# A change to a kernel

A Trainium2 kernel in Tile. Each change is traced through the code before it is run; then its result is given, and at the end why.

## The inputs

From the reference program:

~~~python
D_MODEL = 1024
BATCH = 1
SEQ = 512
DEPTH = 1
DEC_BATCH = 8
DEC_SEQ = 1
PAST_LEN = 4096
PAGE_SIZE = 128
MIX_WIDTH = D_MODEL
N_HEADS = 8
QK_NOPE = 64
QK_ROPE = 32
V_DIM = 64
MLA_WIDTH = N_HEADS * V_DIM
Q_RANK = D_MODEL // 4
KV_RANK = D_MODEL // 8
CHUNK = 128
N_CG = 8
CG_WIDTH = MIX_WIDTH - MLA_WIDTH
CG_DIM = CG_WIDTH // N_CG
D_FF = 2816
CONV_W = 3
PLE_DIM = 256
ROPE_THETA = 10000.0
EPS = 1e-6
Q_BLOCK = 128
SCALE = (QK_NOPE + QK_ROPE) ** -0.5
OFF_KV = Q_RANK
OFF_KR = Q_RANK + KV_RANK
OFF_U = OFF_KR + QK_ROPE
OFF_V = OFF_U + CG_WIDTH
IN_WIDTH = OFF_V + CG_WIDTH
kernel_name = 'hybrid_mla_chunkmlp_convffn_ple_step'
~~~

The reference program's inputs, by name, type and shape:

~~~text
x_prompt: float32 [1, 512, 1024]
x_sample: float32 [8, 1, 1024]
cache_ckv: float32 [1, 320, 128, 128]
cache_krope: float32 [1, 320, 128, 32]
state_conv: float32 [1, 8, 2, 5632]
page_table: int32 [8, 32]
p_prompt: float32 [1, 1, 512, 256]
p_sample: float32 [1, 8, 1, 256]
attn_norm_w: float32 [1, 1024]
w_in: float32 [1, 1024, 1440]
q_norm_w: float32 [1, 256]
w_uq: float32 [1, 256, 768]
q_nope_norm_w: float32 [1, 64]
q_rope_norm_w: float32 [1, 32]
kv_norm_w: float32 [1, 128]
k_rope_norm_w: float32 [1, 32]
w_uk: float32 [1, 128, 8, 64]
k_nope_norm_w: float32 [1, 64]
w_uv: float32 [1, 128, 8, 64]
w_s: float32 [1, 8, 128, 128]
b_s: float32 [1, 8, 128]
w_o: float32 [1, 1024, 1024]
ffn_norm_w: float32 [1, 1024]
w_ff_in: float32 [1, 1024, 5632]
conv_w: float32 [1, 3, 5632]
conv_b: float32 [1, 5632]
w_ff_out: float32 [1, 2816, 1024]
ple_norm_w: float32 [1, 1024]
w_ple_gate: float32 [1, 1024, 1024]
w_ple_proj: float32 [1, 256, 1024]
ple_post_norm_w: float32 [1, 1024]
~~~

## The kernel

This version passes the check below. Parts that the changes do not touch are left out, as marked.

~~~python
from contextlib import ExitStack
import concourse.bass as bass
import concourse.tile as tile
from concourse import mybir
from concourse._compat import with_exitstack
F32 = mybir.dt.float32
F32R = mybir.dt.float32r
BF16 = mybir.dt.bfloat16
I32 = mybir.dt.int32
U32 = mybir.dt.uint32
AF = mybir.ActivationFunctionType
ALU = mybir.AluOpType
AX = mybir.AxisListType
PSUM = bass.MemoryType.PSUM
D = 1024
T = 512
B = 8
NT = T + B
HT = NT // 2
DN = 64
DR = 32
DQ = DN + DR
R = 128
NPG = 32
NPOOL = 320
PAGE = 128
CGW = 512
NFF = 22
SCALE = float(DQ) ** -0.5
EPS = 1e-6
NCONST = 1389
NEARLY = 685
NEG = -1.0e30
NU = 20
NW = 9
NWR = 3
NG = 10
NAT = 8
KRQ = 4
SGS = (59, 60, 62, 63)
EF = 3
PF = 2
@with_exitstack
def trunk_step(ctx: ExitStack, tc: tile.TileContext, I, O):
    nc = tc.nc
    cp = ctx.enter_context(tc.tile_pool(name="cp", bufs=1))
    up = ctx.enter_context(tc.tile_pool(name="up", bufs=1))
    pmm = ctx.enter_context(tc.tile_pool(name="pmm", bufs=3, space=PSUM))
    pms = ctx.enter_context(tc.tile_pool(name="pms", bufs=2, space=PSUM))
    uid = [0]
    def nm(s):
        uid[0] += 1
        return f"{s}_{uid[0]}"
    def U(dt=F32):
        return up.tile([128, 1040], dt, tag="U", name=nm("u"), bufs=NU)
    def W(dt=F32):
        return up.tile([128, 1024], dt, tag="W", name=nm("w"), bufs=NW)
    def WR(dt=F32):
        return up.tile([128, 1024], dt, tag="WR", name=nm("wr"), bufs=NWR)
    def G(dt=F32):
        return up.tile([128, 520], dt, tag="G", name=nm("g"), bufs=NG)
    def A(dt=F32):
        return up.tile([128, 520], dt, tag="A", name=nm("a"), bufs=NAT)
    def Q(dt=F32):
        return up.tile([128, 512], dt, tag="sq", name=nm("sq"), bufs=3)
    def S(w=16, dt=F32):
        return up.tile([128, w], dt, tag=f"s{w}", name=nm("s"), bufs=10 if w == 16 else 1)
    def const(shape, dt, name):
        return cp.tile(shape, dt, tag=name, name=name)
    def mm():
        return pmm.tile([128, 2, 512], F32, tag="mm", name=nm("mm"))
    def ms():
        return pms.tile([128, 512], F32, tag="ms", name=nm("ms"))
    def u3(t, a, b):
        return t[:, 0:a * b].rearrange("p (a b) -> p a b", a=a)
    def pair(n, dt=F32):
        return [u3(U(dt), 2, NT) for _ in range(n)]
    g_at = const([128, 8], F32, "g_at")
    nc.sync.dma_start(g_at, I["g_at"])
    cst = const([128, NCONST], F32, "cst")
    off = [0]
    def take(n):
        off[0] += n
        return cst[:, off[0] - n:off[0]]
    g_ff, g_pl, g_po, g_q = take(8), take(8), take(8), take(2)
    g_kv, g_kr, g_qr = take(128), take(32), take(32)
    pid = take(1)
    g_qn, g_kn = take(1), take(1)
    rope_t = take(320).rearrange("p (t f) -> p t f", t=5)
    ident = take(128)
    sel = take(8)
    sel_last = take(8)
    assert off[0] == NEARLY
    trilT = take(128)
    maskf = take(128)
    cw = take(176).rearrange("p (m k) -> p m k", k=4)
    row8 = take(272)
    gqk8 = row8[:8, 0:128].rearrange("p (a d) -> p a d", a=2)
    ws8 = row8[:8, 128:144].rearrange("p (a d) -> p a d", a=2)
    eye8 = row8[:8, 144:272].rearrange("p (a d) -> p a d", a=2)
    ones = const([128, 128], F32, "ones")
    nc.vector.memset(ones, 1.0)
    inv_n = const([128, 3], F32, "inv_n")
    for i, n in enumerate((256, 128, 32)):
        nc.vector.memset(inv_n[:, i:i + 1], 1.0 / n)
    def sub(dl, src, dh, eng="v"):
        return (nc.vector if eng == "v" else nc.gpsimd).tensor_sub(dl, src, dh.bitcast(F32))
    def split(dh, dl, src, scale=None, h="a", l="v"):
        if h == "a":
            if scale is None:
                nc.scalar.copy(dh, src)
            else:
                nc.scalar.activation(dh, src, AF.Copy, scale=scale)
        else:
            nc.vector.tensor_copy(dh, src)
        if scale is None:
            sub(dl, src, dh, l)
        else:
            nc.vector.scalar_tensor_tensor(dl, src, scale, dh.bitcast(F32), op0=ALU.mult, op1=ALU.subtract)
    def mm3(out, lh, ll, rh, rl, start, stop):
        nc.tensor.matmul(out, lh, rh, start=start, stop=False)
        nc.tensor.matmul(out, lh, rl, start=False, stop=False)
        return nc.tensor.matmul(out, ll, rh, start=False, stop=stop)
    def mm_cols(out, lhsT, rhs, start=True, stop=True):
        for q in range(0, 128, 32):
            r = nc.tensor.matmul(out[q:q + 32], lhsT[:, q:q + 32], rhs, start=start, stop=stop, tile_position=(0, q))
        return r
    def newton(out, var, y0, t):
        nc.vector.scalar_tensor_tensor(t, var, -0.5, t, op0=ALU.mult, op1=ALU.mult)
        nc.vector.scalar_tensor_tensor(out, t, 1.5, y0, op0=ALU.add, op1=ALU.mult)
    def rsqrt_big(out, var, y0, t):
        nc.scalar.activation(y0, var, AF.Ln)
        nc.scalar.activation(y0, y0, AF.Exp, scale=-0.5)
        nc.scalar.activation(t, y0, AF.Square)
        newton(out, var, y0, t)
    def rsqrt_small(out, var, y, t):
        nc.vector.tensor_scalar(y.bitcast(I32), var.bitcast(I32), 1, None, op0=ALU.arith_shift_right)
        nc.vector.tensor_scalar(y.bitcast(I32), y.bitcast(I32), -1.0, float(0x5F3759DF), op0=ALU.mult, op1=ALU.add)
        for i in range(3):
            nc.vector.tensor_mul(t, y, y)
            newton(out if i == 2 else y, var, y, t)
    wunits = []
    wraw = []
    wsrc = {}
    wtiles = []
    def wq_add(src, w, l="v", scale=None, tile_=W, parts=1):
        cuts = [(i * w // parts, (i + 1) * w // parts) for i in range(parts)]
        wunits.append((src, l, scale or [None] * parts, tile_, cuts))
        return len(wunits) - 1
    def wload(i):
        while len(wraw) <= i:
            src, _, _, _, cuts = wunits[len(wraw)]
            wraw.append(WR())
            for a, b in cuts if len(wraw) == 1 else [(0, cuts[-1][1])]:
                nc.sync.dma_start(wraw[-1][:, a:b], src[:, a:b])
    def wget(i, ahead=3):
        while len(wtiles) < min(i + 1 + ahead, len(wunits)):
            n = len(wtiles)
            wload(n)
            _, l, scale, tile_, cuts = wunits[n]
            wh, wl = tile_(F32R), tile_(F32R)
            for (a, b), sc in zip(cuts, scale):
                split(wh[:, a:b], wl[:, a:b], wraw[n][:, a:b], scale=sc, l=l)
            wsrc[n], wraw[n] = wraw[n], None
            wtiles.append((wh, wl))
        return wtiles[i]
    k_qkr = [wq_add(I["w_qkr"][j], 832, tile_=U, parts=1 if j else 2) for j in range(4)]
    k_uq = [wq_add(I["w_uq"][j], 768, scale=[g_q[:, i:i + 1] for i in range(2)], parts=2) for j in range(2)]
    k_u = [wq_add(I["w_u"][m], 1024) for m in range(4)]
    k_v = [wq_add(I["w_v"][j], 1024) for j in range(4)]
    class Norm:
        def __init__(self):
            self.acc = None
        def add(self, src):
            q = G()
            nc.scalar.activation(q, src, AF.Square)
            if self.acc is None:
                self.acc = q
            else:
                nc.vector.tensor_add(self.acc, self.acc, q)
        def finish(self, out):
            var, y0, t = G(), G(), G()
            for b in range(2):
                bs = slice(b * HT, (b + 1) * HT)
                ps = ms()
                nc.tensor.matmul(ps[:, 0:HT], ones, self.acc[:, bs], start=True, stop=True)
                nc.vector.tensor_scalar(var[:, bs], ps[:, 0:HT], 1.0 / D, EPS, op0=ALU.mult, op1=ALU.add)
            rsqrt_big(out, var, y0, t)
    nc.scalar.preload_act_table_set("natural_log_exp_and_others")
    TOK = [(0, 128), (128, 128), (256, 128), (384, 128), (512, 8)]
    ORD = (4, 0, 1, 2, 3)
    ps = ms()
    for i in range(7):
        nc.tensor.matmul(ps[:, 0:128], ones, ones, start=True, stop=True)
    xh, xl = [], []
    zps = [mm() for _ in range(2)]
    n0 = Norm()
    wz = []
    rstd_b = const([128, NT], F32, "rstd_b")
    rtok = const([128, 5], F32, "rtok")
    nc.gpsimd.memset(rtok, 1.0)
    xs = up.tile([128, 256], F32, tag="ss", name="xs", bufs=2).rearrange("p (k t) -> p k t", k=8)
    ps4 = mm()
    def z_mm(t, j):
        if t == 4:
            for i in range(2):
                k = 2 * j + i
                q = 32 * (k % 4)
                nc.tensor.matmul(ps4[q:q + 32, 0, 0:416], xs[:, k], u3(wsrc[k_qkr[j]], 2, 416)[:, i], start=k < 4, stop=k >= 4,
                                 tile_position=(0, q))
            return
        t0, n = TOK[t]
        sl = slice(t0, t0 + n)
        wh, wl = wz[j]
        for i in range(2):
            mm3(zps[t // 2][:n, t % 2, 0:416], xh[j][:, i, sl], xl[j][:, i, sl], u3(wh, 2, 416)[:, i], u3(wl, 2, 416)[:, i],
                j == 0 and i == 0, j == 3 and i == 1)
    xr = []
# ... lines 219 to 225 left out
    for j in range(4):
# ... lines 227 to 235 left out
        for i in range(2):
            n0.add(xr[j][i])
        xr[j] = None
        if j < 2:
# ... lines 240 to 242 left out
    def u_mm(m):
        wh, wl = wget(k_u[m], 1)
        wh, wl = u3(wh, 8, 128), u3(wl, 8, 128)
        ps = mm()
        for kt in range(8):
            j, i = kt // 2, kt % 2
            for b in range(2):
                bs = slice(b * HT, (b + 1) * HT)
                mm3(ps[:, b, 0:HT], wh[:, kt], wl[:, kt], xh[j][:, i, bs], xl[j][:, i, bs], kt == 0, kt == 7)
        uT[m] = A()
        nc.vector.tensor_mul(u3(uT[m], 2, HT), ps[:, :, 0:HT], u3(rstd_b, 2, HT))
        nc.scalar.activation(uT[m], uT[m], AF.Gelu_apprx_tanh)
    sqs = [S(), S()]
# ... lines 256 to 258 left out
    def z_out(t):
# ... lines 260 to 262 left out
        if t == 4:
            nc.gpsimd.memset(zr[4][:, 0:416], 1.0)
        z = zps[t // 2][:n, t % 2, 0:416] if t < 4 else ps4[:8, 1, 0:416]
        if t == 4:
            part = Q()
# ... lines 268 to 271 left out
        for i, (a, b) in enumerate(((0, 256), (256, 384), (384, 416))):
            k = t * 3 + i
            nc.scalar.activation(junk[:n, a:b], z[:, a:b], AF.Square, accum_out=ssq[:n, k:k + 1])
    for ts_ in ((4, 0, 1), (2, 3)):
        for t in ts_:
# ... lines 277 to 288 left out
    def t3(s):
        return s[:, 0:15].rearrange("p (t i) -> p t i", t=5)
# ... lines 291 to 304 left out
    ct_h, ct_l = (up.tile([128, NT], F32R, tag="P2", name=nm("ct"), bufs=2) for _ in range(2))
    def rope_tables(dst, g):
        nc.vector.tensor_mul(dst[:, :, 0:32], rope_t[:, :, 0:32], g.unsqueeze(1).to_broadcast([128, 5, 32]))
        nc.vector.tensor_mul(dst[:, :, 32:48], rope_t[:, :, 32:48], g[:, 16:32].unsqueeze(1).to_broadcast([128, 5, 16]))
        nc.vector.tensor_mul(dst[:, :, 48:64], rope_t[:, :, 48:64], g[:, 0:16].unsqueeze(1).to_broadcast([128, 5, 16]))
    def rope(dst, src, cos, sn, a, b, eng=nc.vector):
        eng.tensor_mul(a, src, cos)
        eng.tensor_mul(b[:, :, 0:16], src[:, :, 16:32], sn[:, :, 0:16])
        eng.tensor_mul(b[:, :, 16:32], src[:, :, 0:16], sn[:, :, 16:32])
        eng.tensor_add(dst, a, b)
# ... lines 315 to 319 left out
    for ts_, ssq in zip(((4, 0, 1), (2, 3)), sqs):
        y0, tt, comb = S(), S(), S()
        lo, hi = (0, 15) if 4 in ts_ else (6, 12)
        nc.vector.tensor_mul(ssq[:, lo:hi], ssq[:, lo:hi], rs3[:, lo:hi])
        nc.vector.tensor_scalar(ssq[:, lo:hi], ssq[:, lo:hi], EPS, None, op0=ALU.add)
        rsqrt_small(comb[:, lo:hi], ssq[:, lo:hi], y0[:, lo:hi], tt[:, lo:hi])
        nc.vector.tensor_mul(t3(comb)[:, lo // 3:hi // 3], t3(comb)[:, lo // 3:hi // 3],
                             rtok[:, lo // 3:hi // 3].unsqueeze(2).to_broadcast([128, (hi - lo) // 3, 3]))
# ... lines 328 to 354 left out
    for s in range(2):
        th, tl = (up.tile([128, 2, 260], F32R, tag="P", name=nm("wuk"), bufs=4) for _ in range(2))
        split(th[:, :, 0:256], tl[:, :, 0:256], u3(wuk32, 2, 256))
        wukq.append((th, tl))
    wuq = [wget(k_uq[j], 0) for j in range(2)]
    def h96(t, n=128):
        return t[:n, 0:768].rearrange("p (h d) -> p h d", d=DQ)
# ... lines 362 to 368 left out
    for t in ORD:
# ... lines 370 to 372 left out
        for hf in range(2):
            wh, wl = wuq[hf]
            pq = ms()
            for i in range(2):
                mm3(pq[:n, 0:384], qlat[t][:, i * 128:i * 128 + n], qlat[t][:, 256 + i * 128:256 + i * 128 + n],
                    u3(wh, 2, 384)[:, i], u3(wl, 2, 384)[:, i], i == 0, i == 1)
            hs = slice(hf * 4, hf * 4 + 4)
            nc.scalar.copy(q3[:, hs], pq[:n, 0:384].rearrange("p (h d) -> p h d", d=DQ))
            sq = Q()
            nc.scalar.activation(sq[:n, 0:384], pq[:n, 0:384], AF.Square)
            s3_ = sq[:n, 0:384].rearrange("p (h d) -> p h d", d=DQ)
            nc.vector.tensor_reduce(stat[:n, t, hf * 4:hf * 4 + 4], s3_[:, :, 0:DN], axis=AX.X, op=ALU.add)
            nc.vector.tensor_reduce(stat[:n, t, 16 + hf * 4:20 + hf * 4], s3_[:, :, DN:DQ], axis=AX.X, op=ALU.add)
        pk = ms()
        for a in range(2):
            mm3(pk[:n, a * 256:a * 256 + 256], ct_h[:, t0:t0 + n], ct_l[:, t0:t0 + n],
                wukq[0][0][:, a, 0:256], wukq[0][1][:, a, 0:256], True, True)
        nc.scalar.copy(k3[:, :, 0:DN], pk[:n].rearrange("p (h d) -> p h d", d=DN))
        sk = Q()
        nc.scalar.activation(sk[:n, 0:512], pk[:n], AF.Square)
        nc.vector.tensor_reduce(stat[:n, t, 8:16], sk[:n, 0:512].rearrange("p (h d) -> p h d", d=DN), axis=AX.X, op=ALU.add)
    u_mm(1)
    nc.vector.tensor_scalar(stat[:, :, 0:16], stat[:, :, 0:16], 1.0 / DN, EPS, op0=ALU.mult, op1=ALU.add)
    nc.vector.tensor_scalar(stat[:, :, 16:24], stat[:, :, 16:24], 1.0 / DR, EPS, op0=ALU.mult, op1=ALU.add)
    rsqrt_small(rsd, stat, yt, yt2)
    for t in ORD:
        n = TOK[t][1]
        eng = nc.gpsimd if t > 1 and t < 4 else nc.vector
        q3, k3 = h96(qtok[t], n), h96(ktok[t], n)
        eng.tensor_mul(k3[:, :, 0:DN], k3[:, :, 0:DN], rsd[:n, t, 8:16].unsqueeze(2).to_broadcast([n, 8, DN]))
        nc.scalar.copy(k3[:, :, DN:DQ], krt[:n, t:t + 1].to_broadcast([n, 8, DR]))
        eng.tensor_mul(q3[:, :, 0:DN], q3[:, :, 0:DN], rsd[:n, t, 0:8].unsqueeze(2).to_broadcast([n, 8, DN]))
        eng.tensor_mul(q3[:, :, DN:DQ], q3[:, :, DN:DQ], rsd[:n, t, 16:24].unsqueeze(2).to_broadcast([n, 8, DR]))
        ab = G()
        rope(q3[:, :, DN:DQ], q3[:, :, DN:DQ], rt_q[:n, t, 0:32].unsqueeze(1).to_broadcast([n, 8, DR]),
             rt_q[:n, t, 32:64].unsqueeze(1).to_broadcast([n, 8, DR]),
             ab[:n, 0:256].rearrange("p (h d) -> p h d", d=DR), ab[:n, 256:512].rearrange("p (h d) -> p h d", d=DR), eng)
# ... lines 410 to 418 left out
    def s_queries(after):
# ... lines 420 to 424 left out
        for j in range(4):
            nc.scalar.copy(qbd[32 * j:32 * j + 32, :, j, :], qgT[64:96].rearrange("p h b -> p b h"))
        nc.vector.tensor_mul(h96(ks_, 8)[:, :, 0:DN], h96(ks_, 8)[:, :, 0:DN], gqk8[:, 0:1].to_broadcast([8, 8, DN]))
        nc.vector.tensor_mul(qs_[:8, 0:768], qs_[:8, 0:768], ks_[:8, 0:768])
        snew = S()
        nc.vector.tensor_reduce(snew[:8, 0:8], h96(qs_, 8), axis=AX.X, op=ALU.add)
        nc.vector.tensor_scalar(snew[:8, 0:8], snew[:8, 0:8], SCALE, None, op0=ALU.mult)
        nc.vector.tensor_mul(snall[:8], eye8[:, 0].rearrange("p (b h) -> p b h", b=8),
                             snew[:8, 0:8].unsqueeze(1).to_broadcast([8, 8, 8]))
        nc.vector.tensor_add(snall[:8], snall[:8], eye8[:, 1].rearrange("p (b h) -> p b h", b=8))
    def s_folded(after):
        ps = ms()
        with tc.issue_after(after.ins):
            for h in range(8):
                nc.tensor.matmul(ps[:, h * 8:h * 8 + 8], wukT[0:64, h * 128:(h + 1) * 128], qgT[0:64, h], start=True, stop=True)
        nc.vector.tensor_copy(qtil.rearrange("p h b -> p (h b)"), ps[:, 0:64])
# ... lines 441 to 447 left out
    def v_out(t, ps):
        n = TOK[t][1]
        vg[t] = G()
        nc.scalar.activation(vg[t][:n, 0:512], ps, AF.Gelu_apprx_tanh, scale=rtok[:n, t:t + 1])
    def v_mm(t):
        t0, n = TOK[t]
        sl = slice(t0, t0 + n)
        ps = mm()[:n, 0]
        for j in range(4):
            wh, wl = wget(k_v[j], 3 - j)
            for i in range(2):
                last = mm3(ps, xh[j][:, i, sl], xl[j][:, i, sl], u3(wh, 2, 512)[:, i], u3(wl, 2, 512)[:, i],
                           j == 0 and i == 0, j == 3 and i == 1)
        v_out(t, ps)
        return last
    def mix(t):
# ... lines 464 to 469 left out
            mx = G()
            m3 = mx[:8, 0:512].rearrange("p (g d) -> p g d", g=8)
            nc.vector.tensor_mul(m3, v[:8, 0:512].rearrange("p (g d) -> p g d", g=8), ws8[:, 0].unsqueeze(2).to_broadcast([8, 8, 64]))
            nc.vector.tensor_add(m3, m3, ws8[:, 1].unsqueeze(2).to_broadcast([8, 8, 64]))
            ps = ms()
            for gp in range(4):
                nc.tensor.transpose(ps[:, gp * 8:gp * 8 + 8], mx[:8, gp * 128:(gp + 1) * 128], ident[:8, :8])
            for gp in range(4):
                nc.vector.tensor_mul(sgr[gp // 2][:, gp % 2, T:NT], ps[:, gp * 8:gp * 8 + 8], uT[gp][:, T:NT])
            return
        vh, vl = Q(F32R), Q(F32R)
        split(vh, vl, v[:, 0:512])
        ps = mm()
        for gp in range(4):
            o = ps[:, gp // 2, (gp % 2) * 256:(gp % 2) * 256 + 256]
            gs = slice(gp * 128, gp * 128 + 128)
            rs = slice(gp * 256, gp * 256 + 256)
            mm3(o, vh[:, gs], vl[:, gs], wsh[:, rs], wsl[:, rs], True, True)
        mt = G()
        mv = u3(mt, 4, 128)
        for i in range(2):
            pr = slice(64 * i, 64 * i + 64)
            for a in range(2):
                nc.vector.tensor_add(mv[pr, 2 * a:2 * a + 2],
                                     ps[pr, a].rearrange("p (g c t) -> p g c t", c=2, t=128)[:, :, i],
                                     u3(bsb, 4, 128)[pr, 2 * a:2 * a + 2])
        for gp in range(4):
            nc.gpsimd.tensor_mul(sgr[gp // 2][:, gp % 2, t0:t0 + n], mv[:, gp], uT[gp][:, t0:t0 + n])
    pts = const([1, 256], I32, "pts")
    nc.sync.dma_start(pts, I["pt"])
    ptq = const([128, 64], I32, "ptq")
    for j in range(4):
        nc.sync.dma_start(
            ptq[32 * j:32 * j + 32], I["pt4"][j:j + 1].to_broadcast([32, 64]))
    idx = const([128, 64], I32, "idx")
    nc.vector.tensor_scalar(idx, ptq, 32.0, pid, op0=ALU.mult, op1=ALU.add)
    page_dma, subs, squares, kmms, exps = [], [], [], [], []
    pages = {}
    def s_load_group(b, g):
        if g == 0:
            sh, sl = wukq[b % 2]
            hf = "p (a h) -> p a h"
            nc.scalar.copy(sh[:, :, 256:260], qtil[:, :, b].rearrange(hf, a=2))
            nc.vector.tensor_sub(sl[:, :, 256:260], qtil[:, :, b].rearrange(hf, a=2), sh[:, :, 256:260].bitcast(F32))
            pages[b] = (WR(), [])
        krT, pg = pages[b]
        with ExitStack() as es:
            if subs:
                es.enter_context(tc.issue_after(subs[-1].ins))
            nc.gpsimd.indirect_dma_start(
                krT[:, g * 128:(g + 1) * 128], None, I["krT"],
                bass.IndirectOffsetOnAxis(ap=idx.bitcast(U32)[:, b * 8 + g:b * 8 + g + 1], axis=0))
        pv = u3(page_tile(b, g), 4, 256)
        pg.append(pv)
        pi = b * NPG + g * 4
        with ExitStack() as es:
            if pi >= 8:
                es.enter_context(tc.issue_after(page_dma[pi - 5].ins))
            _, rs = nc.values_load_multi_w_load_instructions(
                pts[0:1, pi:pi + 4], engines=[mybir.EngineType.SP],
                skip_runtime_bounds_check_because="the page table only holds pages of the pool")
        for j in range(4):
            page_dma.append(nc.sync.dma_start(pv[:, j], I["pages"][bass.ds(rs[j], 1)].rearrange("a p f -> (a p) f")))
    def page_tile(b, g):
        if b == 0 or (b > 1 and g in (1, 4, 7)):
            return W()
        return U()
    def s_load(b):
        for g in range(8):
            s_load_group(b, g)
    identb = const([128, 128], BF16, "identb")
    nc.vector.tensor_copy(identb, ident)
    maskb = const([128, 128], BF16, "maskb")
    nc.vector.tensor_copy(maskb, maskf)
    atr = pair(2)
    pq_ = {}
    def prep_items(hp, after=None):
        qk = [None] * 4
        pq_[hp] = [None, qk]
        def v_step():
            cs = slice(hp * 128, hp * 128 + 128)
            ps = ms()
            for t in range(4):
                ts_ = slice(t * 128, t * 128 + 128)
                nc.tensor.matmul(ps[:, ts_], ct[:, ts_], wuv[:, cs], start=True, stop=True)
            v = G()
            nc.scalar.copy(v[:, 0:512], ps)
            pq_[hp][0] = v
        def t_step(c, w):
            h = 2 * hp + c
            src, sc = ((qtok, gq96), (ktok, None))[w]
            ps = ms()
            with ExitStack() as es:
                if after:
                    es.enter_context(tc.issue_after(after.ins))
                for t in range(4):
                    nc.tensor.transpose(ps[:96, t * 128:(t + 1) * 128], src[t][:, h * DQ:(h + 1) * DQ], ident)
            th, tl = (A(F32R), A(F32R)) if c else (G(F32R), G(F32R))
            split(th[:96, 0:512], tl[:96, 0:512], ps[:96], scale=None if sc is None else sc[:, 0:1])
            qk[2 * c + w] = (th, tl)
        return [lambda: t_step(0, 0), lambda: t_step(0, 1), lambda: t_step(1, 0), lambda: t_step(1, 1), v_step]
    pst = {}
    def pa_score(hp, qb):
        qk = pq_[hp][1]
        nk = (qb + 1) * 128
        qs = slice(qb * 128, qb * 128 + 128)
        pS = mm()
        for c in range(2):
            (qh, ql), (kh, kl) = qk[2 * c], qk[2 * c + 1]
            s = pS[:, c, 0:nk]
            nc.tensor.matmul(s, qh[:96, qs], kh[:96, 0:nk], start=True, stop=False)
            nc.tensor.matmul(s, qh[:96, qs], kl[:96, 0:nk], start=False, stop=False)
            nc.tensor.matmul(s, ql[:96, qs], kh[:96, 0:nk], start=False, stop=False)
            nc.tensor.matmul(s[:, nk - 128:nk], identb, maskb, start=False, stop=True)
        mx, sm = S(), S()
        nc.vector.tensor_reduce(mx[:, 0:2], pS[:, :, 0:nk], axis=AX.X, op=ALU.max, negate=True)
        p3 = u3(WR(), 2, 512)
        for c in range(2):
            nc.scalar.activation(p3[:, c, 0:nk], pS[:, c, 0:nk], AF.Exp, bias=mx[:, c:c + 1], accum_out=sm[:, c:c + 1])
        nc.vector.reciprocal(sm[:, 0:2], sm[:, 0:2])
        for c in range(2):
            nc.vector.tensor_scalar(p3[:, c, 0:nk], p3[:, c, 0:nk], sm[:, c:c + 1], None, op0=ALU.mult)
        pst[hp, qb] = p3
    def pa_t(hp, qb):
        p3 = pst[hp, qb]
        pT = mm()
        for k in range(qb + 1):
            for c in range(2):
                o = (k % 2) * 256 + c * 128
                nc.tensor.transpose(pT[:, k // 2, o:o + 128], p3[:, c, k * 128:(k + 1) * 128], ident)
        pt_ = U()
        nb = (qb + 1) // 2
        if nb:
            nc.scalar.copy(u3(pt_, 2, 512)[:, 0:nb], pT[:, 0:nb])
        if qb % 2 == 0:
            nc.scalar.copy(pt_[:, nb * 512:nb * 512 + 256], pT[:, nb, 0:256])
        pst[hp, qb] = pt_
    def pa_out(hp, qb):
        pt_, v = pst.pop((hp, qb)), pq_[hp][0]
        qs = slice(qb * 128, qb * 128 + 128)
        po = ms()
        for k in range(qb + 1):
            ks = slice(k * 128, k * 128 + 128)
            nc.tensor.matmul(po[:, 0:256], v[:, ks], pt_[:, k * 256:k * 256 + 256], start=(k == 0), stop=(k == qb))
        for c in range(2):
            pr = slice(64 * c, 64 * c + 64)
            nc.scalar.copy(atr[hp // 2][pr, hp % 2, qs], po[pr, c * 128:c * 128 + 128])
    olT = const([128, 8, 8], F32, "olT")
    csp = {}
    bst = {}
    steps, with_qbd = {}, {}
    def s_split(n):
        if n >= 64:
            return
        b, g = n // 8, n % 8
        pv = pages[b][1][g]
        if n < 12:
            t = U(F32R)
            ch, cl = t[:, 0:512], t[:, 512:1024]
        else:
            ch, cl = A(F32R)[:, 0:512], A(F32R)[:, 0:512]
        raw = pv[:, :, 0:128]
        (nc.gpsimd.tensor_copy if n % 2 else nc.scalar.copy)(u3(ch, 4, 128), raw)
        subs.append(sub(u3(cl, 4, 128), raw, u3(ch, 4, 128), "g"))
        csp[n] = (ch, cl)
    def s_page(q):
        n, j = q // 4, q % 4
        b, g = n // 8, n % 8
        if j == 0:
            for m in (n + 2, n + 3):
                if m not in csp and (m == n + 2 or m > 12):
                    s_split(m)
            if g == 0:
                ss = up.tile([128, 256], F32, tag="ss", name=nm("ss"), bufs=2)
                raw = up.tile([128, 256], F32, tag="raw", name=nm("raw"), bufs=2)
                sc = up.tile([128, 288], F32, tag="sc", name=nm("sc"), bufs=2)
                nc.gpsimd.memset(sc[:, 264:288], 0.0)
                nc.gpsimd.tensor_copy(sc[:, 256:264], snall[:, b])
                bst[b] = (ss, raw, sc)
        ss, raw, sc = bst[b]
        sh, sl = wukq[b % 2]
        ch, cl = csp[n]
        krT, pg = pages[b]
        if j == 0 and g % KRQ == 0:
            pr = ms()
            for i in range(KRQ):
                with ExitStack() as es:
                    if kmms:
                        es.enter_context(tc.issue_after(kmms[-1].ins))
                    r = mm_cols(pr[:, 32 * i:32 * i + 32], krT[:, (g + i) * 128:(g + i + 1) * 128],
                                qbd[:, b].rearrange("p j h -> p (j h)"))
            f = with_qbd.pop(g * 4, None)
            if f:
                f(r)
            nc.scalar.copy(sc[:, g * 32:(g + KRQ) * 32], pr[:, 0:KRQ * 32])
        c = g * 4 + j
        ps = mm()
        js = slice(j * 128, j * 128 + 128)
        for a in range(2):
            last = mm3(ps[:, a, 0:260], ch[:, js], cl[:, js], sh[:, a], sl[:, a], True, True)
        kmms.append(last)
        sq = Q()
        squares.append(nc.scalar.activation(u3(sq, 2, 256), ps[:, :, 0:256], AF.Square))
        nc.scalar.copy(raw[:, c * 8:c * 8 + 8].rearrange("p (a h) -> p a h", a=2), ps[:, :, 256:260])
        nc.vector.tensor_reduce(ss[:, c * 8:c * 8 + 8], sq.rearrange("p (h d) -> p h d", d=DN), axis=AX.X, op=ALU.add)
        if j == 3:
            csp.pop(n)
            if g == 7:
                pages[b] = (None, pg)
                s_softmax(b)
    def s_softmax(b):
        ss, raw, scp = bst[b]
        sc = scp[:, 0:264]
        s3 = sc.rearrange("p (c h) -> p c h", h=8)
        yt = G()
        y0, t = yt[:, 0:256], yt[:, 256:512]
        m1, m2, psum = S(), S(), S()
        def act(*args, **kw):
            with tc.issue_after(squares[-1].ins):
                exps.append(nc.scalar.activation(*args, **kw))
        bst[b] = (scp, psum)
        hold = {}
        def after_keys(f):
            with tc.issue_after(kmms[-1].ins):
                f()
        def mx_t(after=None):
            hold["t"] = ms()
            with tc.issue_after((after or kmms[-1]).ins):
                nc.tensor.transpose(hold["t"][:8, 0:128], m1[:, 0:8], ident)
        def mx_all():
            nc.vector.tensor_reduce(m2[:8, 0:1], hold["t"][:8, 0:128], axis=AX.X, op=ALU.max)
            nc.vector.tensor_mul(m2[:8, 8:16], ident[:8, 0:8], m2[:8, 0:1].to_broadcast([8, 8]))
        def mx_b():
            after_keys(lambda: nc.tensor.matmul(hold["t"][:, 128:136], ones[:8], m2[:8, 8:16], start=True, stop=True))
        def var():
            nc.gpsimd.tensor_scalar(ss, ss, 1.0 / DN, EPS, op0=ALU.mult, op1=ALU.add)
            act(y0, ss, AF.Ln)
        def square():
            act(t, y0, AF.Square)
            nc.vector.tensor_mul(raw, raw, y0)
        with_qbd[16] = mx_t
        steps.update({
            4: var,
            5: lambda: act(y0, y0, AF.Exp, scale=-0.5),
            6: square,
            7: lambda: nc.vector.scalar_tensor_tensor(t, ss, -0.5, t, op0=ALU.mult, op1=ALU.mult),
            8: lambda: nc.vector.scalar_tensor_tensor(raw, t, 1.5, raw, op0=ALU.add, op1=ALU.mult),
            9: lambda: nc.vector.tensor_add(sc[:, 0:256], sc[:, 0:256], raw),
            10: lambda: nc.vector.tensor_reduce(m1[:, 0:8], s3.rearrange("p c h -> p h c"), axis=AX.X, op=ALU.max),
            17: mx_all,
            20: mx_b,
            21: lambda: nc.vector.tensor_sub(s3, s3, hold["t"][:, 128:136].unsqueeze(1).to_broadcast([128, 33, 8])),
            23: lambda: act(sc, sc, AF.Exp),
            24: lambda: nc.vector.tensor_reduce(psum[:, 0:8], s3.rearrange("p c h -> p h c"), axis=AX.X, op=ALU.add),
            27: lambda: s_pv(b),
            29: lambda: s_out(b),
        })
    def s_pv(b):
        scp, psum = bst.pop(b)
        pg = pages.pop(b)[1]
        po = ms()
        for c in range(32):
            q = 32 * (c % 4)
            with ExitStack() as es:
                if c == 0:
                    es.enter_context(tc.issue_after(kmms[-1].ins))
                nc.tensor.matmul(po[q:q + 32, 0:128], scp[:, c * 8:c * 8 + 32], pg[c // 4][:, c % 4, 128:256],
                                 start=(c < 4), stop=(c >= 28), tile_position=(0, q))
        bst[b] = (po, psum, scp)
        with_qbd[0] = lambda after: s_fin(b, after)
    def s_out(b):
        po, psum, scp = bst.pop(b)
        ol = Q()[:, 0:128]
        with tc.issue_after(squares[-1].ins):
            nc.scalar.copy(ol, po[:, 0:128])
        bst[b] = (ol, psum, scp)
    def s_fin(b, after):
        ol, psum, scp = bst.pop(b)
        pt_ = ms()
        with tc.issue_after(after.ins):
            mm_cols(pt_[:, 0:8], ol, sel, stop=False)
        mm_cols(pt_[:, 0:8], cnew, scp[:, 256:264], start=False)
        mm_cols(pt_[:, 8:16], ones, psum[:, 0:8])
        rc = S()
        nc.vector.reciprocal(rc[:, 0:8], pt_[:, 8:16])
        nc.vector.tensor_mul(olT[:, :, b], pt_[:, 0:8], rc[:, 0:8])
    cur = [0]
    def split_all(tiles, l):
        hs, ls = [], []
        for v in tiles:
            hs += pair(1, F32R)
            ls += pair(1, F32R)
            split(hs[-1], ls[-1], v, l=l)
        return hs, ls
    def s_pages(k):
        for _ in range(k):
            s_page(cur[0])
            cur[0] += 1
            f = steps.pop((cur[0] - 1) % 32, None)
            if f:
                f()
    v_mm(4)
    wsr = W()
    nc.sync.dma_start(wsr[:, 0:1024], I["wsT"])
    nc.vector.tensor_mul(u3(wsr, 8, 128), u3(wsr, 8, 128), trilT.unsqueeze(1).to_broadcast([128, 8, 128]))
    wsh, wsl = WR(F32R), WR(F32R)
    split(wsh[:, 0:1024], wsl[:, 0:1024], wsr[:, 0:1024])
    v_mm(0)
    mix(4)
    v1 = v_mm(1)
    s_queries(v1)
    mix(0)
    v2 = v_mm(2)
    s_folded(v2)
    mix(1)
    v3 = v_mm(3)
    tc.keep_in_program_order(nc.scalar.preload_act_table_set("natural_log_exp_and_others"))
    wuv = G()
    nc.sync.dma_start(wuv[:, 0:512], I["w_uv"])
    s_load(0)
    s_split(0)
    s_split(1)
    p0 = prep_items(0, v3)
    p0[0]()
    p0[1]()
    mix(2)
    p0[2]()
    p0[3]()
    mix(3)
    p0[4]()
    blocks = [(hp, qb) for hp in range(4) for qb in range(4)]
    pa_score(0, 0)
    for i, (hp, qb) in enumerate(blocks):
        if qb == 0 and hp < 3:
            pitems = prep_items(hp + 1)
        items = [] if hp == 3 else [pitems[0:2], pitems[2:4], pitems[4:5], []][qb]
        if i + 1 < 16:
            pa_score(*blocks[i + 1])
        pa_t(hp, qb)
        s_pages(1)
        for it in items[:1]:
            it()
        s_pages(1)
        if i:
            pa_out(*blocks[i - 1])
        for it in items[1:]:
            it()
        if 10 <= i < 14:
            s_load_group(1, i - 10)
    pa_out(*blocks[15])
    THIRDS = [(0, 8), (8, 8), (16, 6)]
    k_o = [wq_add(I["w_o"][i], 1024) for i in range(8)]
    k_fi, k_fo, k_pp = {}, {}, {}
    for th, (f0, nf) in enumerate(THIRDS):
        for f in range(f0, f0 + nf):
            for m in (f, NFF + f):
                k_fi[m] = wq_add(I["w_ffi"][m], 1024)
        for m in range(8):
            if th == 2 and m in (0, PF):
                k_pp[m > 0] = wq_add(I["w_pp"][int(m > 0)], 1024)
            k_fo[th, m] = wq_add(I["w_ffo"][th][m], nf * 128)
    k_pg = [wq_add(I["w_pg"][m], 1024) for m in range(8)]
    sgh, sgl = [], []
    while cur[0] < 256:
        n = cur[0] // 4
        b, g = n // 8, n % 8
        s_pages(4)
        if n + 4 < 16:
            s_load_group((n + 4) // 8, (n + 4) % 8)
        if 16 <= n + 6 < 64:
            s_load_group((n + 6) // 8, (n + 6) % 8)
        if n in SGS:
            i, k = divmod(SGS.index(n), 2)
            if k == 0:
                sgh += pair(1, F32R)
                sgl += pair(1, F32R)
            split(sgh[i][:, k], sgl[i][:, k], sgr[i][:, k], l="g")
        if n == 63:
            wget(k_o[0], 3)
            x = pair(4)
            for j in range(4):
                nc.sync.dma_start(x[j], I["xT"][j])
    def halves(v):
        return v.rearrange("p (b t) -> p b t", b=2)
    def o_half(i, ah, al, last=None):
        with tc.issue_after(exps[-1].ins):
            wh, wl = wget(k_o[i])
        wh, wl = (w.rearrange("p (m k c) -> p m k c", m=2, k=4) for w in (wh, wl))
        for mi in range(2):
            m = 2 * (i % 4) + mi
            ps = mm()
            for kt in range(4):
                for b in range(2):
                    bs = slice(b * HT, (b + 1) * HT)
                    mm3(ps[:, b, 0:HT], wh[:, mi, kt], wl[:, mi, kt], ah[kt // 2][:, kt % 2, bs], al[kt // 2][:, kt % 2, bs],
                        kt == 0, kt == 3)
            xv = x[m // 2][:, m % 2]
            nc.vector.tensor_add(halves(xv), halves(xv), ps[:, :, 0:HT])
            if last:
                last(m, xv)
    with_qbd.pop(0)(kmms[-1])
    steps[16] = with_qbd.pop(16)
    for k in sorted(steps):
        steps[k]()
    with_qbd.pop(0)(kmms[-1])
    ps = ms()
    for gp in range(4):
        nc.tensor.matmul(ps[:, gp * 16:gp * 16 + 16], wuv[:, gp * 128:(gp + 1) * 128],
                         olT[:, 2 * gp:2 * gp + 2].rearrange("p h b -> p (h b)"), start=True, stop=True)
    for i in range(2):
        pr = slice(64 * i, 64 * i + 64)
        for a in range(2):
            src = ps[pr, a * 32:a * 32 + 32].rearrange("p (g h b) -> p g h b", h=2, b=8)[:, :, i]
            nc.vector.tensor_copy(atr[a][pr, :, T:NT], src)
    ath, atl = split_all(atr, "v")
    for i in range(4):
        o_half(i, sgh, sgl)
    def wkt(k, nk):
        return [u3(w, nk, 128) for w in wget(k)]
    def proj_kt(ps, w, acts, kts, nk):
        for kt in kts:
            ah, al = acts(kt)
            for b in range(2):
                bs = slice(b * HT, (b + 1) * HT)
                mm3(ps[b][:, 0:HT], w[0][:, kt], w[1][:, kt], ah[:, bs], al[:, bs], kt == 0, kt == nk - 1)
    def proj(k, acts, nk):
        ps = mm()
        proj_kt((ps[:, 0], ps[:, 1]), wkt(k, nk), acts, range(nk), nk)
        return ps
    def proj_two(ks, acts, nk):
        ps, w = [], []
        for k in ks:
            w.append(wkt(k, nk))
            ps.append(mm())
            proj_kt((ps[-1][:, 0], ps[-1][:, 1]), w[-1], acts, range(nk - 1), nk)
        for p_, w_ in zip(ps, w):
            proj_kt((p_[:, 0], p_[:, 1]), w_, acts, [nk - 1], nk)
        return ps
    def proj_apart(k, acts, nk):
        w = wkt(k, nk)
        ps = [ms(), ms()]
        for b in range(2):
            bs = slice(b * HT, (b + 1) * HT)
            for kt in range(nk):
                ah, al = acts(kt)
                mm3(ps[b][:, 0:HT], w[0][:, kt], w[1][:, kt], ah[:, bs], al[:, bs], kt == 0, kt == nk - 1)
        return ps
    nf_ = Norm()
    hnh, hnl = [], []
    def ff_in(m, xv):
        if m % 2 == 0:
            hnh.extend(pair(1, F32R))
            hnl.extend(pair(1, F32R))
        split(hnh[m // 2][:, m % 2], hnl[m // 2][:, m % 2], xv, scale=g_ff[:, m:m + 1])
        nf_.add(xv)
    for i in range(4, 8):
        o_half(i, ath, atl, ff_in)
    hist = WR()
    nc.sync.dma_start(hist[:, 0:704], I["hist"])
    hb = up.tile([128, 44, 8], F32, tag="P2", name="hb", bufs=2)
    convb = up.tile([128, 44, 10], F32, tag="P2", name="convb", bufs=2)
# ... lines 931 to 938 left out
    NA = 4
    abuf = []
    for i in range(NA):
        t = up.tile([128, NT + 2], F32, tag="P", name=nm("abuf"), bufs=4)
# ... lines 943 to 945 left out
    def hn(kt):
        return hnh[kt // 2][:, kt % 2], hnl[kt // 2][:, kt % 2]
    def ff_half(m, ps):
        a = abuf[acnt[0] % NA]
        acnt[0] += 1
        nc.vector.tensor_mul(halves(a[:, 2:]), ps[:, :, 0:HT], halves(rstd_b))
        c = A()
        nc.scalar.activation(c[:, 0:T], a[:, 2:T + 2], AF.Identity, scale=cw[:, m, 2:3], bias=cw[:, m, 3:4])
        nc.vector.scalar_tensor_tensor(c[:, 0:T], a[:, 1:T + 1], cw[:, m, 1:2], c[:, 0:T], op0=ALU.mult, op1=ALU.add)
        nc.vector.scalar_tensor_tensor(c[:, 0:T], a[:, 0:T], cw[:, m, 0:1], c[:, 0:T], op0=ALU.mult, op1=ALU.add)
        nc.vector.scalar_tensor_tensor(c[:, T:NT], a[:, T + 2:NT + 2], cw[:, m, 2:3], hb[:, m], op0=ALU.mult, op1=ALU.add)
        nc.scalar.copy(convb[:, m], a[:, T:NT + 2])
        return c
    np_, ne = Norm(), Norm()
    e = []
    def e_mm(m):
        wh, wl = (w[:, 0:1024].rearrange("p (m k c) -> p m k c", m=4, k=2)[:, m % 4] for w in wget(k_pp[m // 4]))
        ps = mm()
        for kt in range(2):
            for b in range(2):
                bs = slice(b * HT, (b + 1) * HT)
                mm3(ps[:, b, 0:HT], wh[:, kt], wl[:, kt], peh[:, kt, bs], pel[:, kt, bs], kt == 0, kt == 1)
        e.append(up.tile([128, NT], F32, tag="P", name=nm("e"), bufs=4) if m < 4 else A())
        nc.scalar.copy(halves(e[m]), ps[:, :, 0:HT])
        ne.add(e[m])
    hph, hpl = [], []
    for th, (f0, nf) in enumerate(THIRDS):
        acth, actl = pair(nf // 2, F32R), pair(nf // 2, F32R)
        for f in range(nf):
# ... lines 975 to 980 left out
            ks = k_fi[f0 + f], k_fi[NFF + f0 + f]
            pg, pu = proj_two(ks, hn, 8) if f0 + f == 0 else (proj(k, hn, 8) for k in ks)
            if f0 + f == 0:
                nc.scalar.preload_act_table_set("natural_log_exp_and_others")
# ... lines 985 to 990 left out
        if th == 2:
            for m in range(EF):
                e_mm(m)
        def act(kt):
            return acth[kt // 2][:, kt % 2], actl[kt // 2][:, kt % 2]
        first = proj_two([k_fo[th, m] for m in range(2)], act, nf)
        for m in range(8):
            ps = first[m] if m < 2 else proj(k_fo[th, m], act, nf)
            xv = x[m // 2][:, m % 2]
            nc.vector.tensor_add(halves(xv), halves(xv), ps[:, :, 0:HT])
            if th == 2:
# ... lines 1002 to 1004 left out
                split(hph[m // 2][:, m % 2], hpl[m // 2][:, m % 2], xv, scale=g_pl[:, m:m + 1])
                np_.add(xv)
                if m + EF < 8:
                    e_mm(m + EF)
    nc.sync.dma_start(O["conv"], convb)
    for m in range(8):
        ps = (proj if m < 7 else proj_apart)(k_pg[m], lambda kt: (hph[kt // 2][:, kt % 2], hpl[kt // 2][:, kt % 2]), 8)
        if m == 0:
            nc.scalar.preload_act_table_set("natural_log_exp_and_others")
# ... lines 1014 to 1017 left out
        nc.vector.scalar_tensor_tensor(ev, ev, g_po[:, m:m + 1], rse, op0=ALU.mult, op1=ALU.mult)
        for b in range(2) if m == 7 else (slice(0, 2),):
            def part(v):
                return halves(v)[:, b]
            sg = A()
            nc.vector.tensor_mul(part(sg), ps[b][:, 0:HT] if m == 7 else ps[:, b, 0:HT], part(rstd_b))
            nc.scalar.activation(part(sg), part(sg), AF.Sigmoid)
            nc.vector.tensor_mul(part(sg), part(sg), part(ev))
            nc.vector.tensor_add(part(sg), part(sg), part(xv))
            nc.sync.dma_start(halves(O["yT"][m])[:, b], part(sg))
def _layout(inp):
# ... lines 1029 to 1032 left out
    def tiles(w):
        k, m = w.shape
        return ac(w.reshape(k // 128, 128, m // 128, 128).transpose(2, 1, 0, 3))
    def vec(v):
        return v.reshape(-1, 128).T
# ... lines 1038 to 1043 left out
    for t in range(5):
        pos = (np.arange(128) + 128 * t if t < 4 else np.full(128, NPG * PAGE)).astype(f)
        ang = (pos[:, None] * inv[None]).astype(f)
        c, s = np.cos(ang).astype(f), np.sin(ang).astype(f)
        tab[:, t] = np.concatenate([c, c, -s, s], 1)
    def over(r, n=128):
        return np.broadcast_to(np.reshape(r, (1, -1)), (n, np.size(r)))
    def col(v):
        return np.concatenate([v, np.ones(128 - v.size, f)])[:, None]
# ... lines 1053 to 1058 left out
    a["cst"] = np.concatenate(
        [vec(g["ffn_norm_w"][0]), vec(g["ple_norm_w"][0]), vec(g["ple_post_norm_w"][0]),
# ... lines 1061 to 1063 left out
         np.tile(np.eye(32, 8, dtype=f), (4, 1)), np.tile(np.eye(32, 8, -24, dtype=f), (4, 1)), np.triu(np.ones((128, 128), f)),
# ... lines 1065 to 1093 left out
_OUTS = {"yT": (8, 128, NT), "ckv": (NT, R), "krope": (NT, DR), "vp": (128, CGW), "vs": (8, CGW),
         "conv": (128, 44, 10), "convh": (128, 44, 8)}
def kernel(**inputs):
# ... lines 1097 to 1101 left out
    I = {k: nc.dram_tensor(k, v.shape, mybir.dt.from_np(v.dtype), kind="ExternalInput").ap() for k, v in arrays.items()}
    O = {k: nc.dram_tensor("out_" + k, s, F32, kind="ExternalOutput").ap() for k, s in _OUTS.items()}
    I["w_ffo"] = [I["w_ffo0"], I["w_ffo1"], I["w_ffo2"]]
    with tile.TileContext(nc) as tc:
        trunk_step(tc, I, O)
    res = _run(nc, [arrays], core_ids=[0]).results[0]
# ... lines 1108 to 1120 left out
~~~

## The check

Each version is built for the chip and then run in the instruction-level simulator with its race detector on. The run must end, and the outputs must be finite and agree with the reference within bounds. A version can fail by a data race, a semaphore race, a deadlock, NaN or inf, wrong values, a read of memory that it has not written, or a refusal by the build. The simulator fills memory that was never written with NaN and refuses most reads of bytes that still belong to an earlier tile. Tile gives a tile its slot at its first write; tiles of one tag take their slots in the order in which the code first writes them, while other ready work may be reordered; a deadlock over slots is found when the kernel is built.

## Change 1, to the kernel above

~~~diff
--- before.py
+++ after.py
@@ -617,6 +617,7 @@
     olT = const([128, 8, 8], F32, "olT")
     csp = {}
     bst = {}
+    bsq = {}
     steps, with_qbd = {}, {}
     def s_split(n):
         if n >= 64:
@@ -668,10 +669,17 @@
         for a in range(2):
             last = mm3(ps[:, a, 0:260], ch[:, js], cl[:, js], sh[:, a], sl[:, a], True, True)
         kmms.append(last)
-        sq = Q()
+        two = b > 0
+        if not two:
+            bsq["t"] = Q()
+        elif j % 2 == 0:
+            bsq["t"] = U()
+        sq = bsq["t"][:, two * (j % 2) * 512:two * (j % 2) * 512 + 512]
         squares.append(nc.scalar.activation(u3(sq, 2, 256), ps[:, :, 0:256], AF.Square))
         nc.scalar.copy(raw[:, c * 8:c * 8 + 8].rearrange("p (a h) -> p a h", a=2), ps[:, :, 256:260])
-        nc.vector.tensor_reduce(ss[:, c * 8:c * 8 + 8], sq.rearrange("p (h d) -> p h d", d=DN), axis=AX.X, op=ALU.add)
+        if not two or j % 2:
+            w = 2 if two else 1
+            nc.vector.tensor_reduce(ss[:, (c + 1 - w) * 8:c * 8 + 8], u3(bsq["t"], 8 * w, DN), axis=AX.X, op=ALU.add)
         if j == 3:
             csp.pop(n)
             if g == 7:
@@ -705,7 +713,7 @@
             nc.gpsimd.tensor_scalar(ss, ss, 1.0 / DN, EPS, op0=ALU.mult, op1=ALU.add)
             act(y0, ss, AF.Ln)
         def square():
-            act(t, y0, AF.Square)
+            nc.vector.tensor_mul(t, y0, y0)
             nc.vector.tensor_mul(raw, raw, y0)
         with_qbd[16] = mx_t
         steps.update({
~~~

### Trace

1. The diff, hunk by hunk.
 - Hunk 1 adds the dict `bsq`, which keeps one tile across calls.
 - Hunk 2, in `s_page`: for b == 0 the square still goes to `Q()` (tag `sq`, 3 slots). For b > 0 each even j takes `U()` (tag `U`, `NU = 20`, [128, 1040]), and the odd j writes columns 512:1024 of the same tile.
 - The reduce into `ss` runs once per page for b == 0, and once per two pages at odd j for b > 0, over 16 groups of 64.
 - Hunk 3, in `square()`: `act(t, y0, AF.Square)` becomes `nc.vector.tensor_mul(t, y0, y0)`. It touches `yt` of tag `G`, and `exps` loses one entry per batch.

2. Do the slices match? With b = 0, `two` is False, so the slice is `0:512`, and `u3(bsq["t"], 8, 64)` covers 512 columns. With b = 1 and j = 0 the slice is 0:512. With j = 1 it is 512:1024. At j = 1, c = g*4+1 and w = 2, so `ss[:, (c - 1) * 8:c * 8 + 8]` is 16 columns, against `u3(bsq["t"], 16, 64)` on 0:1024. At j = 3, c = 31, it is 240:256. All 256 columns of `ss` are written once, and both halves are written before the read. Shapes and values are right.

3. Is the new multiply legal? `t` and `y0` are both SBUF halves of one G tile, float32, on the same partitions. `y0` was last written by the `Exp` at step 5, and Tile orders the read after that write. `t` is then read by step 7 as before. `exps[-1]` is used in `o_half` only, where later `Exp` entries exist. Nothing is wrong here.

4. Does the PSUM side change? Each `ps = mm()` has the square and the raw copy as its readers. `pmm` has `bufs=3`. A `ps` slot comes back only once its square has run, and the square is now the first write of a U tile at even j. So the matmuls of the keys depend on U slots. This makes the U count the question.

5. Which U tiles are long lived in the decode loop? `atr = pair(2)` holds 2, read last by `split_all(atr, "v")` after the loop. The allocation of `sgr` is in left-out lines. Its use is printed: `sgr[gp // 2][:, gp % 2, t0:t0 + n]` and `T:NT`, so two tiles of 2 x 520 = 1040 columns, live until the `SGS` splits at n = 59 to 63.

6. Could `sgr` lie outside tag U? In a pool of its own it costs 2 x 4160 = 8320 bytes per partition. Printed tags, in bytes:
 - U 83200, W 36864, WR 12288, G 20800, A 16640, sq 6144.
 - P 4 x 2080 = 8320, P2 4160, s16 640.
 - ss 2048, raw 2048, sc 2304.
 These make 195456. The constants are cst 5556, rstd_b 2080, ones 512, pts 1024, ptq, idx, identb, maskb and olT 256 each, and about 64 of small ones, or 10516. The sum is 205972, and 8320 more gives 214292. The Trainium skill's SBUF page leaves about 208 KiB = 212992 usable. Tiles not printed (`qbd`, `qtil`) only add to it. A widened W does not fit either: batch 0 alone holds 8 of its 9 slots, and two more make 10. WR has 3 slots, and `krT` and `p3` use them. So `sgr` sits in U, and the long-lived count is 4.

7. How long do page tiles live? `page_tile` gives W for b == 0 and for g in (1, 4, 7) when b > 1, otherwise U. Batch 1 therefore holds 8 U, and later batches 5 each. A page's columns 128:256 are read by `s_pv(b)`, which is step 27 of the next batch's 32 pages (g = 6, j = 3). Loads run ahead: after the four pages of group n, `s_load_group` loads n + 6.

8. An early trip: b = 1, n = 13, loading 19. U holds 8 of batch 1, 3 of batch 2 (g = 0, 2, 3), and 4 long lived, or 15. Chunk splits use U for n < 12 only, and 5 slots are free for squares. This trip is safe.

9. Batch 2, group by group. At n = 21 (b = 2, g = 5), after its four pages, the load is n + 6 = 27, batch 3 g = 3. The U tiles are then:
 - batch 1: 8, since `s_pv(1)` has not come.
 - batch 2: g = 0, 2, 3, 5, 6, or 5.
 - batch 3: g = 0, 2, 3, or 3.
 - `atr` 2 and `sgr` 2.
 The total is 20 of 20. The square tiles of n = 21 are released by their reduces, and page 27 of this list takes the last slot. In the previous version nothing asked for U again before `s_pv(1)`, so it fitted exactly.

10. Next is n = 22 (b = 2, g = 6), j = 0: `bsq["t"] = U()`, first written by the `AF.Square` activation. Its turn in tag order is after page 27, and no slot is free. Which of the 20 can be released without it? Batch 1's pages need `s_pv(1)`. Batches 2 and 3 need later `s_pv` calls. `atr` and `sgr` wait for the end. Only `s_pv(1)` is near.

11. Can `s_pv(1)` go ahead of the square? Its first matmul is under `tc.issue_after(kmms[-1].ins)`, and at step 27 `kmms[-1]` is the key product of b = 2, c = 27. That product needs an `mm` slot. Pages c = 24, 25, 26 hold the three, and c = 24's is released only by its square, which waits for U. The cycle is: square of c = 24 → U slot → `s_pv(1)` → key product c = 27 → `mm` slot of c = 24 → square of c = 24. Reordering other ready work cannot break it, since every edge is a slot or a stated dependency.

12. Later batches, for completeness: with b - 1 ≥ 2 the count at g = 5 is 5 + 5 + 3 + 4 = 17, leaving 3, which would suffice. At n = 59 to 63 `sgh` and `sgl` add 4 while fewer pages are loaded, which also fits. Only batch 2 is overfull.

13. Weighing: shapes, values and orders of the new code hold. The slot cycle at b = 2, g = 6 is met whenever `sgr` is in U, which the byte sum supports although its line is left out. The forecast is that the scheduler finds no slot for the square tile at c = 24 of batch 2 and the build reports a deadlock.

Verdict before the run: it deadlocks (chance of passing: 8 in 100).

### Result

The version deadlocked.

~~~text
DeadlockException: Deadlock detected!
Tile abuf_1162_7445 (needed by I-7446, InstMemset from kernel.py::951) is waiting for a slot of tag 'P' of pool 'up' (bufs=4); all of that tag's slots are held by wuk_100_569, wuk_101_570, wuk_98_565, wuk_99_566.
Tile sc_657_3888 (needed by I-3889, InstMemset from kernel.py::647) is waiting for a slot of tag 'sc' of pool 'up' (bufs=2); all of that tag's slots are held by sc_482_2659, sc_570_3284.
Tile a_639_3815 (needed by I-3817, InstTensorCopy from kernel.py::633) is waiting for a slot of tag 'A' of pool 'up' (bufs=8); all of that tag's slots are held by a_600_3512, a_601_3513, a_609_3573, a_610_3574, a_620_3656, a_621_3657, a_629_3720, a_630_3721.
Tile mm_636_3755 (needed by I-3756, InstMatmult from kernel.py::121) is waiting for a slot of tag 'mm' of pool 'pmm' (bufs=3); all of that tag's slots are held by mm_631_3724, mm_633_3735, mm_634_3745.
Tile u_632_3731 (needed by I-3732, InstActivation from kernel.py::678) is waiting for a slot of tag 'U' of pool 'up' (bufs=20); all of that tag's slots are held by u_166_1007, u_167_1008, u_168_1022, u_169_1023, u_417_2318, u_429_2392, u_442_2464, u_454_2532, u_490_2723, u_498_2789, u_509_2857, u_511_2877, u_520_2938, u_532_3038, u_541_3102, u_565_3264, u_580_3364, u_599_3498, u_619_3642, u_628_3706.
If the tiles on a line above must be live at the same time, raise bufs= for their tag or give some of them another tag.
  line 1113, in kernel: with tile.TileContext(nc) as tc:
~~~

## Trying a fix

Steps 9 to 11 found it: u_628_3706 is page 27, the twentieth `U` holder, and u_632_3731 is the square of c = 24. mm_631_3724, mm_633_3735 and mm_634_3745 are c = 24 to 26; mm_636_3755 is c = 27. Only n = 22 needs squares outside `U`.

~~~diff
--- before.py
+++ after.py
@@ -670,5 +670,5 @@
             last = mm3(ps[:, a, 0:260], ch[:, js], cl[:, js], sh[:, a], sl[:, a], True, True)
         kmms.append(last)
-        two = b > 0
+        two = b > 0 and n != 22
         if not two:
             bsq["t"] = Q()
~~~

At n = 22 all four squares take `Q()`, so key product c = 27 and then `s_pv(1)` can run and free 8 `U` slots. During n = 21 there are 19 holders, so paired squares take turns on one slot before page 27. Both reduce widths still cover `ss` once, and no bytes are added. Later batches peak near 18. The remaining risk is a later fault that this deadlock hid. Chance of passing: 88 in 100.

The patched version passed the check.

The run confirms that four squares of tag `sq` at n = 22 open the cycle and that nothing hidden behind it fails the check; the patched version was not run on a chip. The patch cures the fault. It gives up the paired tile and the joint reduce for the pages c = 24 to 27 of batch 2, and the rest of the change stays. Taking page 27 from `W` is another place, untested.

## Why change 1 failed

The rule comes from the code and the stated slot rule: when all slots of its tag are held, a tile waits until one holder is released, so at least one of those releases must not be ordered behind work that needs the waiting tile.

Before the change the squares used tag `sq`, each freed by its own `tensor_reduce`. The load of index 28 (b = 3, g = 4) takes `W`, so after load 27 tag `U` was next requested by load 29 (g = 5), after `s_pv(1)` is traced.

On a chip. The build stops while the instructions are being ordered, so no program exists and nothing reaches a chip.

The trace in hindsight. Steps 9 to 11 decided it, and the message and the passing run bear them out. The split pair `a_629`, `a_630` just before `mm_631` places the waiting square at j = 0 of a group.

Step 6 is false in "P 4 x 2080 = 8320": `abuf` is `NT + 2` = 522 columns, so P is 4 x 2088 = 8352 before padding. Before padding, the printed tags then make 195488, and the total with `sgr` apart is 214324, still over 212992.

Steps 5, 6 and 13 infer from left-out lines that `sgr` lies in `U`. The four early holders, `u_166` to `u_169`, agree with this, though the message does not name `sgr`. The trace named no second fault, and the patched version showed none.

To carry over. When a scratch tile moves to a tag shared with prefetched pages, count the holders at the fullest group, and check whether the release of the oldest pages is ordered behind work that needs the new tile.
